# A change to a kernel

A Trainium2 kernel in Tile. Each change is traced through the code before it is run; then its result is given, and at the end why.

## The inputs

From the reference program:

~~~python
D_MODEL = 2048
BATCH = 1
SEQ = 512
DEPTH = 1
EPS = 1e-6
HEAD_DIM = 128
GLA_HEADS = 4
GLA_DK = 64
GLA_DV = 128
GLA_GATE_RANK = 16
GLA_TAU = 16.0
GLA_CHUNK = 64
DIL_HEADS = 12
DIL_PATTERNS = ((128, 1), (512, 4), (2048, 16))
ROPE_THETA = 500000.0
ROPE_DIM = HEAD_DIM // 4
MASK_VALUE = -1e30
PEER_HEADS = 8
PEER_NKEYS = 128
PEER_NEXPERTS = PEER_NKEYS * PEER_NKEYS
PEER_QDIM = 256
PEER_TOPK = 16
PEER_TOKEN_BLOCK = 128
GLA_QK_W = GLA_HEADS * GLA_DK
GLA_V_W = GLA_HEADS * GLA_DV
DIL_W = DIL_HEADS * HEAD_DIM
MIX_W = GLA_V_W + DIL_W
IN_SPLITS = (GLA_QK_W, GLA_QK_W, GLA_V_W, GLA_GATE_RANK, GLA_GATE_RANK, GLA_V_W, DIL_W, DIL_W, DIL_W)
IN_W = sum(IN_SPLITS)
kernel_name = 'hybrid_gla_dilated_peer_encoder'
_drawn_inputs = setup_inputs
def setup_inputs(seed: int = 0) -> dict:
    key = jax.random.key(seed)
    ks = jax.random.split(key, 16)
    f32 = jnp.float32
    def nrm(k, shape, scale):
        return jax.random.normal(k, shape, f32) * scale
    def gain(k, shape):
        return 1.0 + 0.02 * jax.random.normal(k, shape, f32)
    L = DEPTH
    return {
        'x': nrm(ks[0], (BATCH, SEQ, D_MODEL), 1.0),
        'norm1_g': gain(ks[1], (L, D_MODEL)),
        'w_in': nrm(ks[2], (L, D_MODEL, IN_W), D_MODEL ** -0.5),
        'gla_up_f': nrm(ks[3], (L, GLA_GATE_RANK, GLA_QK_W), GLA_GATE_RANK ** -0.5),
        'gla_bias_f': nrm(ks[4], (L, GLA_QK_W), 0.1),
        'gla_up_b': nrm(ks[5], (L, GLA_GATE_RANK, GLA_QK_W), GLA_GATE_RANK ** -0.5),
        'gla_bias_b': nrm(ks[6], (L, GLA_QK_W), 0.1),
        'gla_out_g': gain(ks[7], (L, GLA_V_W)),
        'q_norm_g': gain(ks[8], (L, HEAD_DIM)),
        'k_norm_g': gain(ks[9], (L, HEAD_DIM)),
        'w_out': nrm(ks[10], (L, MIX_W, D_MODEL), MIX_W ** -0.5),
        'norm2_g': gain(ks[11], (L, D_MODEL)),
        'peer_w_query': nrm(ks[12], (L, D_MODEL, PEER_HEADS * PEER_QDIM), D_MODEL ** -0.5),
        'peer_sub_keys': nrm(ks[13], (L, PEER_HEADS, 2, PEER_NKEYS, PEER_QDIM // 2), (PEER_QDIM // 2) ** -0.5),
        'peer_down': nrm(ks[14], (L, PEER_NEXPERTS, D_MODEL), D_MODEL ** -0.5),
        'peer_up': nrm(ks[15], (L, PEER_NEXPERTS, D_MODEL), PEER_HEADS ** -0.5),
    }
def setup_inputs(seed=0):
    import zlib
    import numpy as np
    out = dict(_drawn_inputs(seed))
    spreads = {}
    factors = {'gla_bias_f': 3.024,
     'gla_bias_b': 2.943,
     'gla_out_g': 12.24,
     'q_norm_g': 6.661,
     'k_norm_g': 5.796,
     'norm2_g': 10.897}
    for name, (base, spread) in spreads.items():
        noise = np.random.default_rng([zlib.crc32(name.encode()), seed]).standard_normal(out[name].shape)
        drawn = base * np.exp(spread * noise) if base else spread * noise
        out[name] = jnp.asarray(drawn.astype(out[name].dtype))
    for name, factor in factors.items():
        out[name] = (out[name] * factor).astype(out[name].dtype)
    return out
~~~

## The kernel

This version passes the check below. Parts that the changes do not touch are left out, as marked.

~~~python
from contextlib import ExitStack
import numpy as np
import concourse.bass as bass
import concourse.tile as tile
from concourse import mybir
from concourse._compat import with_exitstack
from concourse.masks import make_identity
F32 = mybir.dt.float32
F32R = mybir.dt.float32r
BF16 = mybir.dt.bfloat16
I32 = mybir.dt.int32
U32 = mybir.dt.uint32
AF = mybir.ActivationFunctionType
OP = mybir.AluOpType
AX = mybir.AxisListType
PSUM = bass.MemoryType.PSUM
DRAM = bass.MemoryType.DRAM
S = 512
D = 2048
NT = D // 128
NB = S // 128
DENSE = 384
DB = DENSE // 128
EPS = 1e-6
NK = 128
SLOTS = 128
LOW = -3.4e38
# ... lines 28 to 31 left out
        self.src, self.lo_engine = [], []
        self.loaded, self.split = [], []
        self.at = 0
    def add(self, src, lo_engine=None):
# ... lines 36 to 55 left out
    def next(self):
        n = self.at
        self.load(n + self.raw)
        self.halve(n + 1 + min(self.ahead, n))
        self.at += 1
        r = self.split[n]
        self.split[n] = None
        return r
@with_exitstack
def layer(ctx, tc, A, out_t, out_g):
    nc = tc.nc
    ctx.enter_context(tc.manual_schedule())
    def pool(stack, name, bufs=1, **kw):
        if kw.get("space") is not DRAM:
            kw["reuse_waits"] = "tile"
        return stack.enter_context(tc.tile_pool(name=name, bufs=bufs, **kw))
    def copy(out, in_, scale=None):
        if scale is None:
            nc.scalar.copy(out, in_)
        else:
            nc.scalar.activation(out, in_, AF.Copy, scale=scale)
    def split(hi, lo, src):
        nc.scalar.copy(hi, src)
        nc.vector.tensor_tensor(lo, src, hi.bitcast(F32), op=OP.subtract)
    def mm3(out, sh, sl, mh, ml, first, last):
        nc.tensor.matmul(out, sh, mh, start=first, stop=False)
        nc.tensor.matmul(out, sh, ml, start=False, stop=False)
        nc.tensor.matmul(out, sl, mh, start=False, stop=last)
# ... lines 84 to 91 stand in the diff
    ident = const.tile([128, 128], F32, name="ident")
    plan = {}
    clock = [0]
    def at(n, f, *a):
        assert n >= clock[0], (n, clock[0])
        plan.setdefault(n, []).append((f, a))
    def tick():
        for f, a in plan.pop(clock[0], []):
# ... lines 100 to 105 left out
    small = pool(front, "small", 3)
    nc.scalar.preload_act_table_set("natural_log_exp_and_others")
    def rsqrt(ss, n, scale, extra=1.0):
        var = small.tile([128, n], F32, name=f"rs_v{n}")
        nc.vector.tensor_scalar(var, ss, scale, EPS, op0=OP.mult, op1=OP.add)
        r = small.tile([128, n], F32, name=f"rs_r{n}")
        nc.scalar.activation(r, var, AF.Ln)
        nc.scalar.activation(r, r, AF.Exp, scale=-0.5)
        t = small.tile([128, n], F32, name=f"rs_t{n}")
        nc.vector.tensor_tensor(t, var, r, op=OP.mult)
        nc.vector.tensor_tensor(t, t, r, op=OP.mult)
        nc.vector.tensor_scalar(t, t, -0.5, 1.5, op0=OP.mult, op1=OP.add)
        o = small.tile([128, n], F32, name=f"rs_o{n}")
        if extra == 1.0:
            nc.vector.tensor_tensor(o, r, t, op=OP.mult)
        else:
            nc.vector.scalar_tensor_tensor(o, r, extra, t, op0=OP.mult, op1=OP.mult)
        return o
    ones = small.tile([128, 128], F32, name="ones", bufs=1)
    def broadcast(bank, r, nb, out):
        for t in range(nb):
            dg = small.tile([128, 128], F32, name="dg", bufs=2)
            nc.vector.tensor_scalar(dg, ident, r[:, t:t + 1], None, op0=OP.mult)
            nc.tensor.matmul(bank[:, t * 128:(t + 1) * 128], ones, dg, start=True, stop=True)
        copy(out, bank[:, :nb * 128])
    work = front.enter_context(ExitStack())
    wp = pool(work, "wp")
    ws = Stream(nc, wp, "w", 4, 3, 1)
# ... lines 134 to 145 left out
    def pj():
        return ps.tile([128, 512], F32, name="pj", tag="pj", bufs=5)
    def pa():
        return ps.tile([128, 512], F32, name="pa", tag="pa", bufs=3)
    out_stage = front.enter_context(ExitStack())
    with ExitStack() as st:
        s_x = st.enter_context(ExitStack())
        xp = pool(s_x, "xp")
        xh = xp.tile([128, NT, S], F32R, name="xh")
        xl = xp.tile([128, NT, S], F32R, name="xl")
        r1 = xp.tile([128, NB], F32, name="r1")
        rb = xp.tile([128, S], F32, name="rb")
        with ExitStack() as s2:
            ld = pool(s2, "ld", side="right")
# ... lines 160 to 166 stand in the diff
            nc.vector.memset(ones, 1.0)
            sq = ld.tile([128, S], F32, name="sq")
            def x_split(q):
                for a in range(2):
                    dt = 2 * q + a
# ... lines 172 to 188 stand in the diff
                wh, wl = ws.next()
                for a in range(2):
                    dt = 2 * q + a
# ... lines 192 to 200 stand in the diff
                wh, wl = ws.next()
                for a in range(2):
                    dt = 2 * q + a
                    for t in range(NB):
                        ts = slice(t * 128, t * 128 + 128)
                        mm3(o[t], xh[:, dt, ts], xl[:, dt, ts], wh[:, a, :], wl[:, a, :], dt == 0, dt == NT - 1)
                if q == 7:
                    done(o)
                tick()
        with ExitStack() as s2:
# ... lines 211 to 223 left out
            nc.gpsimd.dma_start(og, A["out_g"][0:1, :].to_broadcast([128, 512]))
            keep = gl.tile([128, S], F32, name="keep")
            nc.gpsimd.memset(keep, 1.0)
            nc.gpsimd.memset(keep.rearrange("p (n c) -> p n c", c=64)[:, :, 0:1], 0.0)
            sts = []
            for i in range(4):
                s_ = gl.tile([128, 128], F32, name=f"st{i}")
# ... lines 231 to 241 stand in the diff
            on = None
            G = {}
            def gate1(ct, d):
                rows = slice(32 * d, 32 * d + 16)
                bias = gb[:, d, ct:ct + 1]
                z = pa()
                nc.tensor.matmul(z, up[rows, ct * 128:(ct + 1) * 128], gd[rows, :], start=True, stop=True)
# ... lines 249 to 277 left out
            def gate3(ct, d):
                g = G[ct, d]
                qi, ki, rest = g["qi"], g["ki"], g["rest"]
                dec = gl.tile([128, 8], F32, name=f"dec{ct}{d}")
# ... lines 282 to 286 left out
            def gate4(ct, d):
# ... lines 288 to 291 left out
                kn = gl.tile([128, NB, 128], F32, name=f"kn{ct}{d}")
                copy(kn.rearrange("p t c -> p (t c)"), kt)
                g["kn"] = kn
            def states(ct, d):
                g = G[ct, d]
                sb = gl.tile([128, 8, 128], F32, name=f"sb{ct}{d}")
# ... lines 298 to 316 stand in the diff
                    ct, hp = divmod(h, 2)
                    ts = slice(t * 128, (t + 1) * 128)
                    cs = slice(hp * 64, hp * 64 + 64)
                    sc = pa()
                    for d in range(2):
                        nc.tensor.matmul(sc[:, d * 128:(d + 1) * 128], G[ct, d]["ki"][cs, ts], G[ct, d]["qi"][cs, ts],
# ... lines 323 to 325 left out
            def heads_out(units):
                nonlocal on
                if on is None:
                    on = gl.tile([128, NB, 4, 128], F32, name="on", tag="qk")
                for u in units:
                    t, h = divmod(u, 4)
                    ct, hp = divmod(h, 2)
                    cs = slice(hp * 64, hp * 64 + 64)
# ... lines 334 to 345 left out
                    jk = gl.tile([128, 128], F32, name="jk", bufs=2)
# ... lines 347 to 376 left out
            def done(o):
# ... lines 378 to 384 left out
        with ExitStack() as s2:
            ap = pool(s2, "at", side="right")
            cm = ap.tile([128, NB, S], BF16, name="cm")
            cb = ap.tile([128, NB, S], BF16, name="cb")
            rope = ap.tile([128, 2, NB, 16], F32, name="rope")
            gq = ap.tile([128, 2, 128], F32, name="gq")
            def constants():
                nc.gpsimd.dma_start(rope, A["rope"])
# ... lines 393 to 399 stand in the diff
            qn, tt, pt, prs, sms, ots = {}, {}, {}, {}, {}, {}
            def take(w):
                def f(o):
                    for t in range(NB):
                        n = ap.tile([128, 4, 128], F32, name="qn", bufs=4)
                        copy(n.rearrange("p h c -> p (h c)"), o[t], r1[:, t:t + 1])
                        qn[w, t] = n
                return f
            def normed(w, ts):
                for t in ts:
# ... lines 410 to 418 stand in the diff
                                                       op0=OP.mult, op1=OP.mult)
                    cs_ = rope[:, 0, t:t + 1, :].to_broadcast([128, 4, 16])
                    sn_ = rope[:, 1, t:t + 1, :].to_broadcast([128, 4, 16])
                    x1, x2 = n[:, :, 0:16], n[:, :, 16:32]
                    tm = small.tile([128, 4, 4, 16], F32, name="rt", bufs=2)
                    nc.gpsimd.tensor_tensor(tm[:, 0], x1, cs_, op=OP.mult)
# ... lines 425 to 429 left out
            def turned(w, ts):
# ... lines 431 to 438 left out
            def weigh(us):
                qt, kt = tt[0], tt[1]
                sc = {}
                for u in us:
                    h, t = divmod(u, NB)
                    sc[u] = pa()
# ... lines 445 to 452 stand in the diff
                    nc.scalar.activation(prs[u], prs[u], AF.Exp, bias=sms[u][:, 1:2])
                for u in us:
                    nc.vector.scalar_tensor_tensor(prs[u], prs[u], 1.0, cm[:, u % NB, :], op0=OP.mult, op1=OP.mult,
                                                   accum_out=sms[u][:, 2:3])
                for u in us:
                    nc.vector.reciprocal(sms[u][:, 3:4], sms[u][:, 2:3])
                    nc.vector.tensor_scalar(prs[u], prs[u], sms[u][:, 3:4], None, op0=OP.mult)
            def turn(us):
                for u in us:
# ... lines 462 to 468 stand in the diff
            def mix_load():
                for c in range(4):
                    mt[c] = ap.tile([128, S], F32, name="qn", bufs=4)
                    nc.gpsimd.dma_start(mt[c], mix_d[:, c, :])
            def mix_split(k):
# ... lines 474 to 476 left out
                else:
                    g, c = divmod(k, 2)
                    cs = slice(2 * c, 2 * c + 2)
                    split(mh[g][:, cs, :], ml[g][:, cs, :], mt[-g][:, cs, :])
            def out_granule(o, q):
                wh, wl = ws.next()
                for a in range(2):
                    k, kk = divmod(2 * q + a, 4)
                    f, l = q + a == 0, q == 7 and a == 1
                    for c in range(4):
                        cs = slice(c * 128, c * 128 + 128)
# ... lines 488 to 490 left out
            def mixed(g, us):
                vv = tt[2]
                for u in us:
# ... lines 494 to 505 left out
                    if t == NB - 1:
                        nc.scalar.dma_start(mix_d[:, 4 + 4 * g + h, :], ots[h])
            constants()
            take(0)(q0)
            for g in range(3):
# ... lines 511 to 527 stand in the diff
                else:
                    at(e + 5, mix_load)
                def done(o):
                    tt[2] = ap.tile([128, NB, 512], F32, name="vv")
                    for t in range(NB):
                        copy(tt[2][:, t, :], o[t], r1[:, t:t + 1])
                proj_n(done)
# ... lines 535 to 538 left out
            for q in range(4):
                mh.append(mp.tile([128, 4, S], F32R, name=f"mh{q}"))
                ml.append(mp.tile([128, 4, S], F32R, name=f"ml{q}"))
# ... lines 542 to 553 stand in the diff
                    mixed(2, range(6 + 3 * q, min(16, 9 + 3 * q)))
# ... lines 555 to 562 stand in the diff
    rg = gn.tile([128, 1], F32, name="rg")
    xhl = pool(ctx, "xhl", side="right")
    yh = xhl.tile([128, NT, DENSE], F32R, name="yh")
    yl = xhl.tile([128, NT, DENSE], F32R, name="yl")
    sg = small.tile([128, 4], F32, name="sg", bufs=1)
# ... lines 568 to 599 stand in the diff
        o = [pj() for _ in range(5)]
        for q in range(8):
            out_granule(o, q)
            if q < 4:
                scaled(4 * g - 4 + q)
        residual(g, o)
# ... lines 606 to 612 stand in the diff
    ga = slot.tile([128, SLOTS], F32, name="ga")
# ... lines 614 to 620 stand in the diff
        gh = qp.tile([128, NT, 128], F32R, name="gh")
        gl_ = qp.tile([128, NT, 128], F32R, name="gl")
        sk = qp.tile([128, 16, NK], F32, name="sk")
        nc.gpsimd.dma_start(sk, A["subk"])
        io = qp.tile([128, 16], F32, name="io")
# ... lines 626 to 635 stand in the diff
                nc.tensor.transpose(b[:, c * 128:(c + 1) * 128], xn[:, dt * 128:(dt + 1) * 128], ident)
            nc.scalar.copy(gh[:, 4 * q:4 * q + 4, :].rearrange("p a b -> p (a b)"), b)
            nc.vector.tensor_tensor(gl_[:, 4 * q:4 * q + 4, :].rearrange("p a b -> p (a b)"), b,
                                    gh[:, 4 * q:4 * q + 4, :].bitcast(F32).rearrange("p a b -> p (a b)"),
                                    op=OP.subtract)
        def rstd2():
            b = pa()
            for t in range(DB):
                nc.tensor.matmul(b[:, t:t + 1], sq[:, t * 128:(t + 1) * 128], ones[:, 0:1], start=True, stop=True)
            r = rsqrt(b[:, :DB], DB, 1.0 / D)
            broadcast(pa(), r, DB, rb2)
            s1 = small.tile([128, 1], F32, name="sg1")
            nc.vector.tensor_reduce(s1, sg, axis=AX.X, op=OP.add)
            nc.vector.tensor_copy(rg, rsqrt(s1, 1, 1.0 / D))
        class TopK:
            def __init__(self, t, g, sc):
# ... lines 652 to 686 stand in the diff
                nc.vector.tensor_scalar(sh[:, 0], bp, 4, None, op0=OP.logical_shift_right)
                nc.vector.tensor_scalar(sh[:, 1], bp, 2, None, op0=OP.logical_shift_right)
                pf = qp.tile([128, 2, 2, 16], F32, name="pf", bufs=2)
                a, b = pf[:, :, 0, :], pf[:, :, 1, :]
                nc.vector.scalar_tensor_tensor(a, sh[:, 1], 12.0, sh[:, 0], op0=OP.subtract, op1=OP.max)
                w = qp.tile([128, 2, 2, 16], F32, name="wk", bufs=2)
                nc.vector.scalar_tensor_tensor(w[:, 0], a, -16.0, bp, op0=OP.mult, op1=OP.add)
                nc.vector.scalar_tensor_tensor(w[:, 1], a, -4.0, bp, op0=OP.mult, op1=OP.add)
                nc.vector.scalar_tensor_tensor(b, w[:, 1], 48.0, w[:, 0], op0=OP.subtract, op1=OP.max)
                self.sm = small.tile([128, 6], F32, name="smk", bufs=4)
                for h in range(2):
                    k = (2 * self.g + h) * 16
                    ge, sm, bv = sel[self.t][:, 2, k:k + 16], self.sm, self.bv
                    nc.vector.tensor_scalar(sm[:, 3 * h:3 * h + 1], bv[:, h, 0:1], -1.0, None, op0=OP.mult)
                    nc.scalar.activation(ge, bv[:, h, :], AF.Exp, bias=sm[:, 3 * h:3 * h + 1],
                                         accum_out=sm[:, 3 * h + 1:3 * h + 2])
# ... lines 703 to 713 left out
            def finish(self):
                for h in range(2):
                    k = (2 * self.g + h) * 16
                    ge, sm = sel[self.t][:, 2, k:k + 16], self.sm
                    nc.vector.reciprocal(sm[:, 3 * h + 2:3 * h + 3], sm[:, 3 * h + 1:3 * h + 2])
                    nc.vector.tensor_scalar(ge, ge, sm[:, 3 * h + 2:3 * h + 3], None, op0=OP.mult)
        todo, late = [], []
        order = (0, 1, 2, 3)
        def pieces(n):
            for _ in range(min(n, len(todo))):
                todo.pop(0)()
        def queue(t, g, sc):
            k = TopK(t, g, sc)
            def last():
                k.decode()
# ... lines 729 to 736 stand in the diff
            copy(qg, o[4], rg)
            for c in range(4):
                nc.vector.tensor_tensor(qt[:, c, :DENSE], o[c][:, :DENSE], rb2, op=OP.mult)
            b = pa()
            for c in range(4):
                nc.tensor.transpose(b[:, c * 128:(c + 1) * 128], qg[:, c * 128:(c + 1) * 128], ident)
            copy(qt[:, :, DENSE:], b.rearrange("p (c t) -> p c t", t=128))
            for t in order:
# ... lines 745 to 748 left out
                sc = qp.tile([128, 4, NK], F32, name="sc", bufs=4)
# ... lines 750 to 753 left out
        for g in range(4):
            o = [pj() for _ in range(5)]
            held = None
            for q in range(8):
                w = ws.next()
                for a in range(2):
                    dt = 2 * q + a
                    for c in range(4):
                        cs = slice(c * 128, c * 128 + 128)
# ... lines 763 to 766 left out
                if g == 0:
# ... lines 768 to 770 left out
                        query_g(held, 2 * q - 2, o)
                        query_g(held, 2 * q - 1, o)
# ... lines 773 to 779 stand in the diff
            assert not todo
            scores_of(g, o)
        upv = A["up"].rearrange("(i j) d -> j i d", j=128)
        for sb in range(NK // E):
            for e in range(sb * E, sb * E + E):
                for q in range(2):
                    ws.add(A["downT"][e, :, 8 * q:8 * q + 8, :], nc.gpsimd if e < 3 else None)
# ... lines 787 to 794 left out
        pre, banks = [], []
        def pre_act(new_bank):
            b = new_bank()[:, :DENSE]
            act_half(b, 0)
            act_half(b, 1)
            banks.append(b)
        def pre_store():
# ... lines 802 to 816 stand in the diff
        for t in range(DB):
            b = pa()
            for c in range(3):
                nc.tensor.transpose(b[:, c * 128:(c + 1) * 128], sel[t][:, c, :], ident)
            copy(it[:, :, t * 128:(t + 1) * 128], b[:, :384].rearrange("p (c t) -> p c t", t=128))
    with ExitStack() as st:
# ... lines 823 to 829 stand in the diff
            for q in range(16):
                t0 = tg * 64 + q * 4
                eq = gp.tile([128, 2, 4, 128], F32, name="eq", bufs=3)
                nc.vector.tensor_tensor(eq, it[:, 0:2, t0:t0 + 4].unsqueeze(3).to_broadcast([128, 2, 4, 128]), io4,
                                        op=OP.is_equal)
                nc.gpsimd.tensor_tensor(eq[:, 0], eq[:, 0], it[:, 2, t0:t0 + 4].unsqueeze(2).to_broadcast([128, 4, 128]),
                                        op=OP.mult)
                b = pj().rearrange("p (t i) -> p t i", i=128)
                for u in range(4):
# ... lines 839 to 853 stand in the diff
    def fetch_rows(step):
        if step < 2 * SLOTS:
            k = step % SLOTS
            fetched[step] = t = rows.tile([128, D], F32, name="row", bufs=3)
            nc.gpsimd.indirect_dma_start(out=t, out_offset=None, in_=A["down"] if step < SLOTS else A["up"],
                                         in_offset=bass.IndirectOffsetOnAxis(ap=idx[:, k:k + 1], axis=0))
    def gather(step):
# ... lines 861 to 863 left out
        if step < SLOTS:
            nc.vector.tensor_tensor_reduce(t, t, xn, 1.0, 0.0, OP.mult, OP.add, ga[:, k:k + 1])
            if k == SLOTS - 1:
                nc.scalar.activation(ga, ga, AF.Gelu_apprx_tanh, scale=rg)
                nc.vector.tensor_tensor(ga, ga, gate, op=OP.mult)
        elif k == 0:
            nc.vector.tensor_scalar(xn, t, ga[:, 0:1], None, op0=OP.mult)
        else:
# ... lines 872 to 880 stand in the diff
        def step(self):
# ... lines 882 to 901 stand in the diff
        while pipe and pipe[0].done == 3:
            pipe.pop(0)
        steps[0] += 1
        while gathered[0] < min(2 * SLOTS, steps[0] * 2 * SLOTS // total):
            gather(gathered[0])
# ... lines 907 to 929 stand in the diff
                hi, lo = ws.next()
                for b in range(2):
                    w = av[2 * q + b]
                    for c in range(4):
                        cs = slice(c * 128, (c + 1) * 128)
                        mm3(o[c], hi[:, b, cs], lo[:, b, cs], w.hi, w.lo, q + b == 0, q == 3 and b == 1)
                if q == 3:
                    for c in range(4):
                        dt = 4 * dc + c
                        nc.vector.tensor_tensor(x1[:, dt, :], x1[:, dt, :], o[c], op=OP.add)
                        if sb == NK // E - 1:
                            nc.sync.dma_start(out_t[:, dt, :], x1[:, dt, :])
# ... lines 942 to 948 stand in the diff
    c = np.ascontiguousarray
    x = i["x"][0]
    w = i["w_in"][0]
    cols = [w[:, 0:512], w[:, 512:1024], w[:, 1056:1568]]
    for g in range(3):
        for b in (1568, 3104, 4640):
            cols.append(w[:, b + 512 * g:b + 512 * g + 512])
# ... lines 956 to 968 left out
    same = (p[:, None] // 64) == (p[None, :] // 64)
    tri = np.stack([same & (p[:, None] <= p[None, :]), same & (p[:, None] > p[None, :])], 1).astype(np.int32)
    a = {
        "xT": c(tiles(x.T)),
# ... lines 973 to 1001 left out
    A = {k[3:-5]: nc.dram_tensor(k, v.shape, mybir.dt.from_np(v.dtype), kind="ExternalInput").ap()
         for k, v in arrays.items()}
# ... lines 1004 to 1010 left out
~~~

## The check

Each version is built for the chip and then run in the instruction-level simulator with its race detector on. The run must end, and the outputs must be finite and agree with the reference within bounds. A version can fail by a data race, a semaphore race, a deadlock, NaN or inf, wrong values, a read of memory that it has not written, or a refusal by the build. The simulator fills memory that was never written with NaN and refuses most reads of bytes that still belong to an earlier tile. Tile gives a tile its slot at its first write; tiles of one tag take their slots in the order in which the code first writes them, while other ready work may be reordered; a deadlock over slots is found when the kernel is built.

## Change 1, to the kernel above

~~~diff
--- before.py
+++ after.py
@@ -84,8 +84,9 @@
     const = pool(ctx, "const")
     dram = pool(ctx, "dram", 1, space=DRAM)
     mix_d = dram.tile([128, NT, S], F32, name="mix_d")
-    x1_d = dram.tile([128, D], F32, name="x1_d")
-    gt_d = dram.tile([NK, 128, DENSE], F32, name="gt_d")
+    x1_d = dram.tile([128, NT, DENSE], F32, name="x1_d")
+    x1g_d = dram.tile([128, D], F32, name="x1g_d")
+    gt_d = dram.tile([DENSE // 64, NK // 2, 128, 128], F32, name="gt_d")
     g1 = const.tile([128, NT], F32, name="g1")
     nc.gpsimd.dma_start(g1, A["g1"])
     g2 = const.tile([128, NT], F32, name="g2")
@@ -160,7 +161,9 @@
             xt = []
             for q in range(8):
                 t = ld.tile([128, 2, S], F32, name=f"xt{q}")
-                nc.sync.dma_start(t, A["xT"][:, 2 * q:2 * q + 2, :])
+                for a in range(0, 2, 1 if q == 0 else 2):
+                    w = 1 if q == 0 else 2
+                    nc.sync.dma_start(t[:, a:a + w, :], A["xT"][:, 2 * q + a:2 * q + a + w, :])
                 xt.append(t)
                 ws.load(min(q + 1, 4))
             make_identity(nc, ident)
@@ -172,17 +175,13 @@
                     copy(xh[:, dt, :], xt[q][:, a, :], g1[:, dt:dt + 1])
                     nc.vector.scalar_tensor_tensor(xl[:, dt, :], xt[q][:, a, :], g1[:, dt:dt + 1],
                                                    xh[:, dt, :].bitcast(F32), op0=OP.mult, op1=OP.subtract)
+            def x_square(q):
+                for a in range(2):
+                    dt = 2 * q + a
                     t = sq if dt == 0 else ld.tile([128, S], F32, name="sqt", bufs=3)
                     nc.scalar.square(t, xt[q][:, a, :])
                     if dt:
                         nc.gpsimd.tensor_tensor(sq, sq, t, op=OP.add)
-            def rstd1():
-                b = pa()
-                for t in range(NB):
-                    nc.tensor.matmul(b[:, t:t + 1], sq[:, t * 128:(t + 1) * 128], ones[:, 0:1],
-                                     start=True, stop=True)
-                nc.vector.tensor_copy(r1, rsqrt(b[:, :NB], NB, 1.0 / D))
-                broadcast(pa(), r1, NB, rb)
             o0 = [pj() for _ in range(4)]
             for q in range(8):
                 x_split(q)
@@ -192,9 +191,20 @@
                     for c in range(4):
                         cs = slice(c * 128, c * 128 + 128)
                         mm3(o0[c], wh[:, a, cs], wl[:, a, cs], xh[:, dt, :], xl[:, dt, :], dt == 0, dt == NT - 1)
-                if q == 7:
-                    rstd1()
+                x_square(q)
                 tick()
+            o_gd = pj()
+            wh, wl = ws.next()
+            for dt in range(NT):
+                mm3(o_gd[:48, :], wh[:, dt, :], wl[:, dt, :], xh[:, dt, :], xl[:, dt, :], dt == 0, dt == NT - 1)
+                if dt == 3:
+                    b = pa()
+                    for t in range(NB):
+                        nc.tensor.matmul(b[:, t:t + 1], sq[:, t * 128:(t + 1) * 128], ones[:, 0:1],
+                                         start=True, stop=True)
+                    nc.vector.tensor_copy(r1, rsqrt(b[:, :NB], NB, 1.0 / D))
+                if dt == 11:
+                    broadcast(pa(), r1, NB, rb)
         def proj_n(done):
             o = [pj() for _ in range(NB)]
             for q in range(8):
@@ -231,11 +241,7 @@
                 nc.gpsimd.memset(s_, 0.0)
                 sts.append(s_)
             gd = gl.tile([48, S], F32, name="gd")
-            o = pj()
-            wh, wl = ws.next()
-            for dt in range(NT):
-                mm3(o[:48, :], wh[:, dt, :], wl[:, dt, :], xh[:, dt, :], xl[:, dt, :], dt == 0, dt == NT - 1)
-            nc.vector.tensor_tensor(gd, o[:48, :], rb[:48, :], op=OP.mult)
+            nc.vector.tensor_tensor(gd, o_gd[:48, :], rb[:48, :], op=OP.mult)
             tick()
             va = gl.tile([128, NB, 512], F32, name="va")
             gr = gl.tile([128, NB, 512], F32, name="gr")
@@ -298,19 +304,22 @@
                 g["sb"] = sb
                 order = list(range(8)) if d == 0 else list(range(7, -1, -1))
                 nc.gpsimd.memset(sb[:, order[0], :], 0.0)
-                for j in range(7):
-                    n, nx = order[j], order[j + 1]
-                    if j % 4 == 0:
-                        inc = pa()
-                    hs = slice((n % 2) * 64, (n % 2) * 64 + 64)
-                    io = slice((j % 4) * 128, (j % 4) * 128 + 128)
-                    for hp in range(2):
-                        cs = slice(hp * 64, hp * 64 + 64)
-                        h = 2 * ct + hp
-                        nc.tensor.matmul(inc[cs, io], g["kn"][hs, n // 2, cs],
-                                         va[hs, n // 2, h * 128:(h + 1) * 128], start=True, stop=True)
-                    nc.vector.scalar_tensor_tensor(sb[:, nx, :], sb[:, n, :], g["dec"][:, n:n + 1], inc[:, io],
-                                                   op0=OP.mult, op1=OP.add)
+                for j0 in (0, 4):
+                    js = range(j0, min(7, j0 + 4))
+                    inc = pa()
+                    for j in js:
+                        n = order[j]
+                        hs = slice((n % 2) * 64, (n % 2) * 64 + 64)
+                        for hp in range(2):
+                            cs = slice(hp * 64, hp * 64 + 64)
+                            h = 2 * ct + hp
+                            nc.tensor.matmul(inc[cs, (j - j0) * 128:(j - j0) * 128 + 128], g["kn"][hs, n // 2, cs],
+                                             va[hs, n // 2, h * 128:(h + 1) * 128], start=True, stop=True)
+                    for j in js:
+                        n, nx = order[j], order[j + 1]
+                        nc.vector.scalar_tensor_tensor(sb[:, nx, :], sb[:, n, :], g["dec"][:, n:n + 1],
+                                                       inc[:, (j - j0) * 128:(j - j0) * 128 + 128],
+                                                       op0=OP.mult, op1=OP.add)
             def scores(units):
                 for u in units:
                     t, h = divmod(u, 4)
@@ -393,7 +402,7 @@
                 nc.gpsimd.dma_start(gq[:, 0, :], A["q_g"][0:1, :].to_broadcast([128, 128]))
                 nc.gpsimd.dma_start(gq[:, 1, :], A["k_g"][0:1, :].to_broadcast([128, 128]))
                 for t in range(NB):
-                    c_ = ap.tile([128, S], F32, name="pr", bufs=6)
+                    c_ = ap.tile([128, S], F32, name="pr", bufs=8)
                     nc.gpsimd.dma_start(c_, A["cmul"][:, t, :])
                     nc.vector.tensor_copy(cm[:, t, :], c_)
                     nc.vector.tensor_scalar(cb[:, t, :], c_, 0.0, -1e30, op0=OP.is_equal, op1=OP.mult)
@@ -410,9 +419,8 @@
                     n = qn[w, t]
                     ss = small.tile([128, 4], F32, name="ss4")
                     for h in range(4):
-                        jk = ap.tile([128, 128], F32, name="jka", bufs=2)
-                        nc.vector.scalar_tensor_tensor(jk, n[:, h, :], 1.0, n[:, h, :], op0=OP.mult,
-                                                       op1=OP.mult, accum_out=ss[:, h:h + 1])
+                        jk = ap.tile([128, 128], F32, name="jka", bufs=1)
+                        nc.scalar.activation(jk, n[:, h, :], AF.Square, accum_out=ss[:, h:h + 1])
                     r = rsqrt(ss, 4, 1.0 / 128, 128 ** -0.5 if w == 0 else 1.0)
                     for h in range(4):
                         nc.vector.scalar_tensor_tensor(n[:, h, :], n[:, h, :], r[:, h:h + 1], gq[:, w, :],
@@ -445,8 +453,8 @@
                     nc.tensor.matmul(sc[u], qt[:, h, t * 128:(t + 1) * 128], kt[:, h, :], start=True, stop=True)
                 for u in us:
                     t = u % NB
-                    prs[u] = ap.tile([128, S], F32, name="pr", bufs=6)
-                    sms[u] = small.tile([128, 4], F32, name="sm", bufs=8)
+                    prs[u] = ap.tile([128, S], F32, name="pr", bufs=8)
+                    sms[u] = small.tile([128, 4], F32, name="sm", bufs=9)
                     nc.vector.tensor_tensor_reduce(prs[u], sc[u], cb[:, t, :], 1.0, LOW, OP.add, OP.max,
                                                    sms[u][:, 0:1])
                     nc.vector.tensor_scalar(sms[u][:, 1:2], sms[u][:, 0:1], -1.0, None, op0=OP.mult)
@@ -462,7 +470,7 @@
                     tp = pa()
                     for kb in range(NB):
                         nc.tensor.transpose(tp[:, kb * 128:(kb + 1) * 128], prs[u][:, kb * 128:(kb + 1) * 128], ident)
-                    pt[u] = ap.tile([128, NB, 128], F32, name="pt", bufs=17)
+                    pt[u] = ap.tile([128, NB, 128], F32, name="pt", bufs=16)
                     copy(pt[u].rearrange("p k t -> p (k t)"), tp)
                     del prs[u], sms[u]
             mh, ml, mt = [], [], {}
@@ -511,17 +519,17 @@
                 e = clock[0] - 1
                 for t in range(NB):
                     at(e + 1 + t, normed, 0, (t,))
-                    at(e + 2 + t, turned, 0, (t,))
+                    at(e + 3 + t, turned, 0, (t,))
                 proj_n(take(1))
                 e += 8
                 at(e + 1, normed, 1, (0, 1))
-                at(e + 2, turned, 1, (0, 1))
                 at(e + 2, normed, 1, (2, 3))
-                at(e + 3, turned, 1, (2, 3))
-                us = [tuple(range(3 * k, 16 if k == 4 else 3 * k + 3)) for k in range(5)]
-                for k in range(5):
-                    at(e + 5 + k, turn, us[k])
-                    at(e + 4 + k, weigh, us[k])
+                at(e + 3, turned, 1, (0, 1))
+                at(e + 4, turned, 1, (2, 3))
+                us = [tuple(range(4 * k, 4 * k + 4)) for k in range(4)]
+                for k in range(4):
+                    at(e + 6 + k, turn, us[k])
+                    at(e + 5 + k, weigh, us[k])
                 if g < 2:
                     for k in range(8):
                         at(e + 9 + k, mixed, g, (2 * k, 2 * k + 1))
@@ -542,12 +550,12 @@
             for g in (1, 2):
                 mt[-g] = ap.tile([128, 4, S], F32, name=f"qt{g - 1}")
                 nc.gpsimd.dma_start(mt[-g], mix_d[:, 4 * g:4 * g + 4, :])
-            turn(us[4])
             plan.clear()
             mixed(2, (0, 1, 2))
             mix_split(0)
             mixed(2, (3, 4, 5))
             mix_split(1)
+            turn(us[3])
             o = [pj() for _ in range(5)]
             for q in range(8):
                 if q < 4:
@@ -555,8 +563,6 @@
                 out_granule(o, q)
                 if q < 4:
                     mix_split(2 + q)
-    xres = pool(ctx, "xres", side="right")
-    x1 = xres.tile([128, NT, DENSE], F32, name="x1")
     gn = pool(ctx, "gn", side="right")
     xn = gn.tile([128, D], F32, name="xn")
     rb2 = gn.tile([128, DENSE], F32, name="rb2")
@@ -568,32 +574,36 @@
     sq = small.tile([128, DENSE], F32, name="sq2", bufs=1)
     nc.gpsimd.dma_start(g2, A["g2"])
     tp2 = pool(out_stage, "tp2")
-    xt, xg = {}, {}
+    xt, xg, x1 = {}, {}, {}
     def fetch(g):
+        gs = slice(g * 512, (g + 1) * 512)
         xt[g] = tp2.tile([128, 4, DENSE], F32, name="xt2")
         nc.gpsimd.dma_start(xt[g], A["xT"][:, 4 * g:4 * g + 4, :DENSE])
-        xg[g] = tp2.tile([128, 512], F32, name="xg")
-        nc.gpsimd.dma_start(xg[g], A["xg"][:, g * 512:(g + 1) * 512])
+        xg[g] = tp2.tile([128, 512], F32, name="xg"), tp2.tile([128, 512], F32, name="g2b")
+        nc.gpsimd.dma_start(xg[g][0], A["xg"][:, gs])
+        nc.gpsimd.dma_start(xg[g][1], A["g2r"][0:1, gs].to_broadcast([128, 512]))
     def residual(g, o):
+        gs = slice(g * 512, (g + 1) * 512)
+        x1[g] = tp2.tile([128, 4, DENSE], F32, name="x1")
         for c in range(4):
-            dt = 4 * g + c
-            nc.vector.tensor_tensor(x1[:, dt, :], o[c][:, :DENSE], xt[g][:, c, :], op=OP.add)
-        gs = slice(g * 512, (g + 1) * 512)
-        nc.vector.tensor_tensor(xn[:, gs], o[4], xg[g], op=OP.add)
-        jk = tp2.tile([128, 512], F32, name="jk2")
-        nc.scalar.activation(jk, xn[:, gs], AF.Square, accum_out=sg[:, g:g + 1])
+            nc.vector.tensor_tensor(x1[g][:, c, :], o[c][:, :DENSE], xt[g][:, c, :], op=OP.add)
+        xr = tp2.tile([128, 512], F32, name="xr")
+        nc.vector.tensor_tensor(xr, o[4], xg[g][0], op=OP.add)
+        nc.scalar.activation(o[4], xr, AF.Square, accum_out=sg[:, g:g + 1])
+        nc.vector.tensor_tensor(xn[:, gs], xr, xg[g][1], op=OP.mult)
+        nc.scalar.dma_start(x1g_d[:, gs], xr)
+        nc.scalar.dma_start(x1_d[:, 4 * g:4 * g + 4, :], x1[g])
         if g < 3:
             fetch(g + 1)
     def scaled(dt):
-        nc.scalar.activation(yh[:, dt, :], x1[:, dt, :], AF.Copy, scale=g2[:, dt:dt + 1])
-        nc.vector.scalar_tensor_tensor(yl[:, dt, :], x1[:, dt, :], g2[:, dt:dt + 1], yh[:, dt, :].bitcast(F32),
+        x = x1[dt // 4][:, dt % 4, :]
+        nc.scalar.activation(yh[:, dt, :], x, AF.Copy, scale=g2[:, dt:dt + 1])
+        q = sq if dt == 0 else tp2.tile([128, DENSE], F32, name="q2", bufs=2)
+        nc.scalar.square(q, x)
+        nc.vector.scalar_tensor_tensor(yl[:, dt, :], x, g2[:, dt:dt + 1], yh[:, dt, :].bitcast(F32),
                                        op0=OP.mult, op1=OP.subtract)
-        q = sq
         if dt:
-            q = tp2.tile([128, DENSE], F32, name="q2", bufs=2)
-        nc.gpsimd.tensor_tensor(q, x1[:, dt, :], x1[:, dt, :], op=OP.mult)
-        if dt:
-            nc.gpsimd.tensor_tensor(sq, sq, q, op=OP.add)
+            nc.vector.tensor_tensor(sq, sq, q, op=OP.add)
     fetch(0)
     residual(0, o)
     for g in range(1, 4):
@@ -606,7 +616,6 @@
     for c in range(4):
         scaled(12 + c)
     out_stage.close()
-    nc.scalar.dma_start(x1_d, xn)
     slot = pool(ctx, "slot", side="right")
     idx = slot.tile([128, SLOTS], I32, name="idx")
     gate = slot.tile([128, SLOTS], F32, name="gate")
@@ -614,7 +623,7 @@
     slot2 = ctx.enter_context(ExitStack())
     it = pool(slot2, "slot2", side="right").tile([128, 3, DENSE], F32, name="it")
     E = 8
-    PRE = 6
+    PRE = E
     prep = pool(work, "prep")
     with ExitStack() as st:
         qp = pool(st, "qp")
@@ -626,10 +635,6 @@
         nc.gpsimd.dma_start(io, A["iota"][:, 0:16])
         sel = [qp.tile([128, 3, SLOTS], F32, name=f"sel{t}") for t in range(NB)]
         def turned_x(q):
-            gs = slice(q * 512, q * 512 + 512)
-            g2b = qp.tile([128, 512], F32, name="g2b", tag="sc", bufs=4)
-            nc.gpsimd.dma_start(g2b, A["g2r"][0:1, gs].to_broadcast([128, 512]))
-            nc.vector.tensor_tensor(xn[:, gs], xn[:, gs], g2b, op=OP.mult)
             b = pa()
             for c in range(4):
                 dt = 4 * q + c
@@ -652,35 +657,44 @@
                 self.t, self.g, self.sc = t, g, sc
                 self.tv = qp.tile([128, 4, 16], F32, name="tv", bufs=2)
                 self.ti = qp.tile([128, 4, 16], U32, name="ti", bufs=2)
-            def side(self, m):
-                src, tv, ti = self.sc[:, m, :], self.tv, self.ti
-                rp = qp.tile([128, NK], F32, name="rp", bufs=2)
-                nc.vector.max(tv[:, m, 0:8], src)
-                nc.vector.max_index(ti[:, m, 0:8], tv[:, m, 0:8], src)
-                nc.vector.match_replace(rp, tv[:, m, 0:8], src, LOW)
-                nc.vector.max(tv[:, m, 8:16], rp)
-                nc.vector.max_index(ti[:, m, 8:16], tv[:, m, 8:16], rp)
-            def pairs(self, h):
-                if h == 0:
-                    self.tf = qp.tile([128, 4, 16], F32, name="tf", bufs=2)
-                    nc.gpsimd.tensor_copy(self.tf, self.ti)
-                    self.bv = qp.tile([128, 2, 16], F32, name="bv", bufs=2)
-                    self.bp = qp.tile([128, 2, 16], U32, name="bp", bufs=2)
-                    self.cd = qp.tile([128, 2, 112], F32, name="cd", bufs=2)
-                    tv = self.tv.rearrange("p (h c) k -> p h c k", c=2)
-                    for a0, a1, nb, at_ in ((0, 4, 16, 0), (4, 16, 4, 64)):
-                        na = a1 - a0
-                        nc.vector.tensor_tensor(
-                            self.cd[:, :, at_:at_ + na * nb].rearrange("p h (a b) -> p h a b", b=nb),
-                            tv[:, :, 0, a0:a1].unsqueeze(3).to_broadcast([128, 2, na, nb]),
-                            tv[:, :, 1, 0:nb].unsqueeze(2).to_broadcast([128, 2, na, nb]), op=OP.add)
-                bv, bp, cf = self.bv, self.bp, self.cd[:, h, :]
-                rp = qp.tile([128, 112], F32, name="rp2", bufs=2)
-                nc.vector.max(bv[:, h, 0:8], cf)
-                nc.vector.max_index(bp[:, h, 0:8], bv[:, h, 0:8], cf)
-                nc.vector.match_replace(rp, bv[:, h, 0:8], cf, LOW)
-                nc.vector.max(bv[:, h, 8:16], rp)
-                nc.vector.max_index(bp[:, h, 8:16], bv[:, h, 8:16], rp)
+            def side(self, ms):
+                tv, ti = self.tv, self.ti
+                src = {m: self.sc[:, m, :] for m in ms}
+                rp = {m: qp.tile([128, NK], F32, name="rp", bufs=4) for m in ms}
+                for m in ms:
+                    nc.vector.max(tv[:, m, 0:8], src[m])
+                for m in ms:
+                    nc.vector.match_replace(rp[m], tv[:, m, 0:8], src[m], LOW)
+                for m in ms:
+                    nc.vector.max_index(ti[:, m, 0:8], tv[:, m, 0:8], src[m])
+                for m in ms:
+                    nc.vector.max(tv[:, m, 8:16], rp[m])
+                for m in ms:
+                    nc.vector.max_index(ti[:, m, 8:16], tv[:, m, 8:16], rp[m])
+            def pairs(self):
+                self.tf = qp.tile([128, 4, 16], F32, name="tf", bufs=2)
+                nc.gpsimd.tensor_copy(self.tf, self.ti)
+                self.bv = bv = qp.tile([128, 2, 16], F32, name="bv", bufs=2)
+                self.bp = bp = qp.tile([128, 2, 16], U32, name="bp", bufs=2)
+                cd = qp.tile([128, 2, 112], F32, name="cd", bufs=2)
+                tv = self.tv.rearrange("p (h c) k -> p h c k", c=2)
+                for a0, a1, nb, at_ in ((0, 4, 16, 0), (4, 16, 4, 64)):
+                    na = a1 - a0
+                    nc.vector.tensor_tensor(
+                        cd[:, :, at_:at_ + na * nb].rearrange("p h (a b) -> p h a b", b=nb),
+                        tv[:, :, 0, a0:a1].unsqueeze(3).to_broadcast([128, 2, na, nb]),
+                        tv[:, :, 1, 0:nb].unsqueeze(2).to_broadcast([128, 2, na, nb]), op=OP.add)
+                rp = qp.tile([128, 2, 112], F32, name="rp2", bufs=2)
+                for h in range(2):
+                    nc.vector.max(bv[:, h, 0:8], cd[:, h, :])
+                for h in range(2):
+                    nc.vector.match_replace(rp[:, h, :], bv[:, h, 0:8], cd[:, h, :], LOW)
+                for h in range(2):
+                    nc.vector.max_index(bp[:, h, 0:8], bv[:, h, 0:8], cd[:, h, :])
+                for h in range(2):
+                    nc.vector.max(bv[:, h, 8:16], rp[:, h, :])
+                for h in range(2):
+                    nc.vector.max_index(bp[:, h, 8:16], bv[:, h, 8:16], rp[:, h, :])
             def decode(self):
                 bp = self.bp.bitcast(I32)
                 sh = qp.tile([128, 2, 2, 16], I32, name="sh", bufs=2)
@@ -729,8 +743,7 @@
                 if late:
                     late.pop().finish()
                 late.append(k)
-            todo.extend([lambda: k.side(0), lambda: k.side(1), lambda: k.side(2), lambda: k.side(3),
-                         lambda: k.pairs(0), lambda: k.pairs(1), last])
+            todo.extend([lambda: k.side((0, 1)), lambda: k.side((2, 3)), k.pairs, last])
         def scores_of(g, o):
             qt = qp.tile([128, 4, S], F32, name="qT")
             qg = qp.tile([128, 512], F32, name="qg")
@@ -773,7 +786,7 @@
                     if q == 2:
                         rstd2()
                     held = w
-                pieces(4 if q % 2 else 3)
+                pieces(2)
             if held:
                 query_g(held, NT - 2, o)
                 query_g(held, NT - 1, o)
@@ -802,15 +815,15 @@
             t = prep.tile([128, DENSE], F32, name=f"pre{len(pre)}")
             nc.vector.tensor_tensor(t, banks.pop(0), rb2, op=OP.mult)
             pre.append(t)
-        pieces(4)
-        for k in range(3):
+        pieces(2)
+        for k in range(4):
             pre_act(pj)
-            pieces(8)
+            pieces(4)
             if k:
                 pre_store()
         assert not todo
         late.pop().finish()
-        t = qp.tile([128, SLOTS], F32, name="fi", tag="rp", bufs=2)
+        t = qp.tile([128, SLOTS], F32, name="fi", tag="rp", bufs=4)
         nc.vector.scalar_tensor_tensor(t, sel[3][:, 0, :], 128.0, sel[3][:, 1, :], op0=OP.mult, op1=OP.add)
         nc.vector.tensor_copy(idx, t)
         nc.vector.tensor_copy(gate, sel[3][:, 2, :])
@@ -823,7 +836,6 @@
         gp = pool(st, "gp")
         io = gp.tile([128, 128], F32, name="io128")
         nc.gpsimd.dma_start(io, A["iota"])
-        gtv = gt_d.rearrange("i j t -> j i t")
         io4 = io.unsqueeze(1).unsqueeze(1).to_broadcast([128, 2, 4, 128])
         for tg in range(DENSE // 64):
             gs = [gp.tile([128, 64, 64], F32, name="gs", bufs=3) for _ in range(2)]
@@ -839,15 +851,22 @@
                     nc.tensor.matmul(b[:, u, :], eq[:, 1, u, :], eq[:, 0, u, :], start=True, stop=True)
                 for c in range(2):
                     copy(gs[c][:, :, q * 4:q * 4 + 4], b[:, :, 64 * c:64 * c + 64].rearrange("p t i -> p i t"))
-                if q == 8 and tg in (1, 3, 5):
+                if q == 8 and tg in (1, 3):
                     pre_act(pa)
                 if q == 4 and banks:
                     pre_store()
             for c in range(2):
-                nc.scalar.dma_start(gtv[:, 64 * c:64 * c + 64, tg * 64:(tg + 1) * 64], gs[c])
-        pre_store()
-        assert len(pre) == PRE and not banks
+                nc.scalar.dma_start(gt_d[tg, 32 * c:32 * c + 32].rearrange("a j x -> j a x"),
+                                    gs[c].rearrange("p (a i) t -> p a (i t)", i=2))
+        for k in range(2):
+            pre_act(pa)
+        while banks:
+            pre_store()
+        assert len(pre) == PRE
     slot2.close()
+    xres = pool(ctx, "xres", side="right")
+    x1 = xres.tile([128, NT, DENSE], F32, name="x1")
+    nc.scalar.dma_start(x1, x1_d)
     rows = pool(ctx, "rows", side="right")
     d2 = pool(work, "d2")
     fetched = {}
@@ -872,9 +891,9 @@
             nc.vector.scalar_tensor_tensor(xn, t, ga[:, k:k + 1], xn, op0=OP.mult, op1=OP.add)
     gates = {}
     def fetch_gates(e):
-        if e < NK:
-            gates[e] = d2.tile([128, DENSE], F32, name="g", bufs=4)
-            nc.sync.dma_start(gates[e], gt_d[e])
+        if e < NK and e % 2 == 0:
+            gates[e] = d2.tile([128, DENSE // 64, 2, 64], F32, name="g", bufs=3)
+            nc.sync.dma_start(gates[e].rearrange("p g i t -> p g (i t)"), gt_d[:, e // 2].rearrange("g j x -> j g x"))
     class Weighted:
         def __init__(self, e, a=None, bank=None):
             self.e, self.a, self.bank, self.done = e, a, bank, 0
@@ -882,20 +901,21 @@
             self.done += 1
             if self.done == 1:
                 if self.a is None:
-                    self.a = d2.tile([128, DENSE], F32, name="a", bufs=3)
+                    self.a = prep.tile([128, DENSE], F32, name=f"pre{self.e % E}")
                     nc.vector.tensor_tensor(self.a, self.bank, rb2, op=OP.mult)
                 nc.scalar.activation(self.a, self.a, AF.Gelu_apprx_tanh)
             elif self.done == 2:
-                nc.vector.tensor_tensor(self.a, self.a, gates.pop(self.e), op=OP.mult)
+                v = self.a.rearrange("p (g t) -> p g t", t=64)
+                nc.vector.tensor_tensor(v, v, gates[self.e & -2][:, :, self.e % 2, :], op=OP.mult)
                 self.hi = d2.tile([128, DENSE], F32R, name="ah", bufs=E + 2)
                 nc.scalar.copy(self.hi, self.a)
-                fetch_gates(self.e + 4)
+                fetch_gates(self.e + 5)
             else:
                 self.lo = d2.tile([128, DENSE], F32R, name="al", bufs=E + 2)
                 nc.vector.tensor_tensor(self.lo, self.a, self.hi.bitcast(F32), op=OP.subtract)
     pipe = []
     steps, gathered = [0], [0]
-    total = 32 * (NK // E) - 2 * PRE - 12
+    total = 32 * (NK // E) - 2 * PRE - 8
     def after():
         for w in pipe:
             w.step()
@@ -907,23 +927,27 @@
             gathered[0] += 1
     fetch_rows(0)
     fetch_rows(1)
-    for e in range(4):
+    for e in range(0, 6, 2):
         fetch_gates(e)
     for sb in range(NK // E):
         av = []
         for e in range(E):
-            if sb == 0 and e < PRE:
+            if sb == 0:
                 av.append(Weighted(e, pre[e]))
                 continue
             bank = pa()[:, :DENSE]
             for q in range(2):
                 act_half(bank, q)
-                if sb == 0 and e < PRE + 2:
-                    k = 2 * (e - PRE) + q
-                    pipe.extend(av[2 * k:min(2 * k + 2, PRE)])
                 after()
             av.append(Weighted(sb * E + e, bank=bank))
             pipe.append(av[-1])
+        if sb == 0:
+            for e in range(E):
+                pipe.append(av[e])
+                for w in pipe:
+                    w.step()
+                while pipe and pipe[0].done == 3:
+                    pipe.pop(0)
         for dc in range(4):
             o = [pj()[:, :DENSE] for _ in range(4)]
             for q in range(4):
@@ -942,7 +966,7 @@
                 after()
     assert gathered[0] == 2 * SLOTS and not pipe
     t = rows.tile([128, D], F32, name="row", bufs=3)
-    nc.gpsimd.dma_start(t, x1_d)
+    nc.gpsimd.dma_start(t, x1g_d)
     nc.vector.tensor_tensor(xn, xn, t, op=OP.add)
     nc.sync.dma_start(out_g, xn)
 def _lay_out(i):
~~~

### Trace

1. Hunks in order.
- DRAM tiles `x1_d` [128,16,384], `x1g_d` [128,2048]; `gt_d` becomes [6,64,128,128].
- `xt0` is loaded in two DMAs.
- `x_square` is split off; the `o_gd` projection, `r1` and `rb` move to the end of the first stage.
- `states`: four chunks of matmuls go into one `inc` bank before the four vector updates.
- `pr` 6→8, `sm` 8→9, `pt` 17→16, `jka` 1 buf with a ScalarE Square.
- The attention plan is shifted, with groups of 4 units; `turn(us[3])` moves later.
- `x1` becomes a `tp2` tile per group, spilled and reloaded; `xr` and `g2b` are new; Square writes `o[4]`.
- `PRE` = 8; `side`/`pairs` merged; `pieces` counts; `pre_act` schedule.
- New gate layout; tag `g` has 3 bufs; `pre{e%8}` reused; `total`; `sb == 0` prologue; final read of `x1g_d`.

2. `xt` loads. For q=0, a=0,1 with w=1; for q>0, a=0 with w=2. Both halves of every tile are written.

3. `o_gd`. Tag `pj` has 5 slots, and `o0` (4) plus `o_gd` make 5. The next `pj()` tiles need the readers of `o0` (lines 211 to 223 left out) and the `gd` multiply, which depend only on `rb`. `sq` is complete after `x_square(7)`, before the `dt == 3` matmuls. `r1` is written at dt 3 and read by `broadcast` at dt 11. These `start=True` matmuls go to `pa` banks, not the bank of the open `o_gd` group. The `ws.next()` order depends on whether lines 211 to 223 call it; they are left out.

4. `states`. For d=0, j0=0: n=0,1,2,3, so `hs` is rows 0:64, 64:128, 0:64, 64:128. The writes are `inc[cs, (j - j0) * 128:...]` from `g["kn"][hs, n // 2, cs]` and `va[hs, ...]`.
- j=0: operands at partition 0, outputs on partitions 0:64 and 64:128, columns 0:128.
- j=1: operands at partition 64, the same partitions, columns 128:256, the same bank.
The Trainium skill, TensorE page, states that the row tile position follows the operands' start partition. So j=0 and j=1 are different row tiles writing one bank × quadrant.

5. What ordered them before? The old loop placed `scalar_tensor_tensor(sb[:, nx, :], ..., inc[:, io])` between j and j+1. That VectorE read waits for both matmuls of j. The next matmul into the same bank is a different-engine access to that bank, so it waits for the read. Matmul j therefore completed before matmul j+1 started.

6. What orders them now? All eight matmuls of j=0..3 precede the first vector read. Between `inc[64:128, 0:128]` (rows 0:64) and `inc[0:64, 128:256]` (rows 64:128) there is no other instruction. All of them read `kn` and `va`, which are already complete, so no data wait separates them. Tile gives two TensorE instructions queue order only. The Trainium skill, PSUM page, states that different row tiles cannot access one bank at the same time, that software must synchronise them, and that such writes raise the collision error. In-order start and completion do not prevent overlap in time. For d=1, n=7,6,5,4 alternates in the same way, and j0=4 gives three more alternating chunks. Every `states` call therefore contains unordered writes from two row tiles into one bank. The values would otherwise be right: the columns are disjoint and each matmul has start and stop set.

7. Attention plan, with e the tick before the third projection, which ticks e+1..e+8.
- `weigh` us[k] runs at e+5..e+8, and `turn` at e+6..e+9; `turned(1,(2,3))` at e+4 precedes the first `weigh`.
- At e+6 the plan lists `turn us[0]` before `weigh us[1]`, so at most 8 `pr` tiles are needed even with overlap; 8 bufs and 9 `sm` suffice.
- `weigh` takes 4 `pa()` banks from 3 slots. `sc[3]` waits for the reduce of `sc[0]`, which needs only the first matmul, so there is no cycle.
- `pt`: 16 per group. For g<2 the last `mixed` of g is at e+16, which is e'+0 of the next group, before its first `turn` at e'+6.
- g=2: `turn us[3]` at e+9 is dropped by `plan.clear()` and called by hand after units 0..5. Units 12..14 are mixed at q=2, after it.

8. Residual stage. `tp2` has one buf per name. `x1[g]` is written in `residual(g)`, after `scaled(4*g-4+q)` has read `x1[g-1]` at q<4 and after the spill DMA was issued. Names `xg`, `g2b` and `xr` are distinct. `activation(o[4], xr, Square)` is an fp32 ScalarE write to PSUM that depends on `xr`, so it follows VectorE's read of `o[4]`. The next user of the bank starts a group with `first`. `xn` = `xr`·g2 replaces the removed multiply in `turned_x`, and `x1g_d` holds the unscaled value. All 16 dt of `x1_d` are written before the reload.

9. TopK. Each `queue` adds 4 pieces, and 4 queues give 16; `pieces(2)` × 8 = 16 empties `todo`. At the end, 2 + 4×4 = 18 ≥ 16. `rp` has 4 bufs, 2 used per call, and `fi` declares the matching 4.

10. `pre` counts. Four `pj` banks are made and three stored, leaving one. Then tg0 q4 stores the 4th; tg1 q8 makes one and tg2 q4 stores the 5th; tg3 and tg4 give the 6th; two more make 8 = `PRE`. The held `pj` bank leaves 4 slots for `b`.

11. Gates. `gs[c]` is [j, i 64, t 64]. Expert 64c+2a+i goes to `gt_d[tg, 32c+a, j, i*64+t]`. The read `gt_d[:, e//2]` gives [j, g, (i t)], indexed by `e % 2`, which matches. Fetches 0, 2 and 4 fill the 3 slots. After expert 1, the last reader of gate 0, `fetch_gates(6)` runs. After expert 121, gate 126 is fetched, and it is the last.

12. Pipeline. The prologue leaves av[6] at 2 steps and av[7] at 1. At dc=0, q=3 reads both `lo` tiles after three `after()` calls, which suffices. `after()` is called 16 + 15×32 = 496 times, and `total` = 512−16−8 = 488 ≤ 496, so all 256 gathers finish. SBUF moves both ways: `x1` (24 KiB) leaves the middle stages, while `pre` adds 3 KiB and `pr` 4 KiB less 0.5 KiB for `pt`. The totals cannot be formed from the printed lines.

13. Weighing. Steps 7 to 12 close on printed lines, apart from space. Step 6 is structural: the vector read that separated row tiles 0 and 64 in `inc` is gone, on every schedule, in the first `states` call. That comes before any later stage runs. A space refusal at build would come earlier but is not shown. The forecast is a PSUM bank conflict between TensorE row tiles, reported as a race.

Verdict before the run: it fails with a data race (chance of passing: 22 in 100).

### Result

The version failed with a data race.

~~~text
PsumBankConflict: PSUM bank conflict (core 0): PE WRITE(pa_975) and the earlier PE WRITE(pa_975) both use PSUM bank 7, partitions 0-31, and nothing orders them: the earlier instruction is PE instruction #485 and engine PE is only synchronized with PE instructions through #453. PSUM collision: two Tensor Engine matmuls from different row tiles (stationary operands at SBUF partitions 0 and 64, tiling mode 64x64) write the same PSUM bank quadrant (partitions 0-63 and 0-63) without ordering. The PE array runs different row tiles of one tiling mode concurrently; on trn2 this is NRT error 1004 (PSUM_COLLISION) at 4 or more fp32 columns per matmul and silently wrong sums at 1-2 columns.
Prior Instruction I-976 :  PE Matmult out=[dt.float32@pa_975_set:[[512, 64], [1, 128]]] in=[dt.float32@va_567_set:[[2048, 64], [1, 128]], dt.float32@kn00_801_set:[[512, 64], [1, 64]]] start_tensor_calc=True stop_tensor_calc=True tile_size=(64, 64) tile_position=(0, 0) 
Current Instruction I-978 :  PE Matmult out=[dt.float32@pa_975_set+128:[[512, 64], [1, 128]]] in=[dt.float32@va_567_set+131072:[[2048, 64], [1, 128]], dt.float32@kn00_801_set+32768:[[512, 64], [1, 64]]] start_tensor_calc=True stop_tensor_calc=True tile_size=(64, 64) tile_position=(64, 0) 
~~~

## Trying a fix

Step 6 found this fault. I-976 and I-978 are j=0 and j=1 of `states`: `kn00` at partitions 0 and 64, both into `pa_975`, bank 7, at columns 0 and 128. Each row tile needs its own bank; the four-chunk batch can then stay.

~~~diff
--- before.py
+++ after.py
@@ -307,5 +307,5 @@
                 for j0 in (0, 4):
                     js = range(j0, min(7, j0 + 4))
-                    inc = pa()
+                    inc = [pa(), pa()]
                     for j in js:
                         n = order[j]
@@ -314,10 +314,10 @@
                             cs = slice(hp * 64, hp * 64 + 64)
                             h = 2 * ct + hp
-                            nc.tensor.matmul(inc[cs, (j - j0) * 128:(j - j0) * 128 + 128], g["kn"][hs, n // 2, cs],
+                            nc.tensor.matmul(inc[n % 2][cs, (j - j0) * 128:(j - j0) * 128 + 128], g["kn"][hs, n // 2, cs],
                                              va[hs, n // 2, h * 128:(h + 1) * 128], start=True, stop=True)
                     for j in js:
                         n, nx = order[j], order[j + 1]
                         nc.vector.scalar_tensor_tensor(sb[:, nx, :], sb[:, n, :], g["dec"][:, n:n + 1],
-                                                       inc[:, (j - j0) * 128:(j - j0) * 128 + 128],
+                                                       inc[n % 2][:, (j - j0) * 128:(j - j0) * 128 + 128],
                                                        op0=OP.mult, op1=OP.add)
             def scores(units):
~~~

Even `n` writes one bank from row tile 0 and odd `n` another from row tile 64; both batches contain both parities, and each vector read picks the bank of its own `n`. The new risk is `pa`: four tiles per call from 3 slots. The second batch waits only for reads of the first, which do not need it, so no cycle follows. Later races or wrong values, hidden so far, are the larger doubt. Chance of passing: 77 in 100.

The patched version passed the check.

The run confirms that one bank per row tile cures the fault and that nothing else in the change fails the check; no chip was used. The batch is kept, but each batch holds two of the three `pa` slots instead of one. "waits only for reads of the first" is too narrow: with 3 slots, one tile of the second batch can reuse a slot last held by a tile from before the call.

## Why change 1 failed

The deciding rule is in the Trainium skill, PSUM page: different row tiles must not write one bank at once, and software must order them. The old kernel also alternated row tiles in one `inc`. There the `scalar_tensor_tensor` reading `inc[:, io]` stood between chunks, so the next matmul waited on that read, because Tile orders accesses of two engines to one bank of a tile. A trn2 chip would be harmed too where the writes overlap: error 1004 at 128 columns per matmul (not run).

The trace in hindsight. Step 6 decided it, built on steps 4 and 5. It quoted the adjacent pair `inc[64:128, 0:128]` and `inc[0:64, 128:256]`, which use different quadrants. The message names n=0, hp=0 against n=1, hp=0, both on partitions 0-63, the overlap step 4 had set out.

I-976 and I-978 have the hp=1 matmul of n=0 between them, and it does not order them.

The build succeeded, so the space doubt of steps 12 and 13 is settled. The patched version differs from the failing one only in `states`, so its pass shows that the code which steps 7 to 12 examined passes the check, not that each of their sentences is true. Step 3 rested on left-out lines for the `ws.next()` order and the `o0` readers. Step 13's "Steps 7 to 12 close on printed lines" is false beyond space: the tick count of step 7 needs the left-out lines after `proj_n(done)`, and step 8's "starts a group with `first`" rests on matmul lines that are left out.

Step 12 is false in "0.5 KiB for `pt`": one `pt` buffer is 4 × 128 fp32 values per partition, which is 2 KiB. Step 8's "`tp2` has one buf per name" is false for `q2`, which has 2. Step 7's "e+16, which is e'+0" counts two projections per group. The next group's `take(0)` projection likely stands in the left-out lines, and with its 8 ticks e+16 is e'−8; the last `mixed` still precedes the first `turn`.

To carry over. When matmuls are batched ahead of the PSUM read that used to separate them, list each matmul's operand start partition and its output bank and quadrants. Different row tiles of one tiling mode writing one bank quadrant need separate PSUM tiles, or a wait or an explicit drain between them.
